# A change to a kernel

A Trainium2 kernel in raw Bass. Each change is traced through the code before it is run; then its result is given, and at the end why.

## The inputs

From the reference program:

~~~python
D_MODEL = 1024
BATCH = 1
SEQ = 512
DEPTH = 2
CHUNK = 64
Q_BLOCK = 128
N_MIXERS = 2
DIFF_HEADS = 8
DIFF_HEAD_DIM = D_MODEL // (2 * DIFF_HEADS)
SB_HEADS = 16
SB_HEAD_DIM = D_MODEL // SB_HEADS
N_GROUPS = 4
EXPERTS_PER_GROUP = 8
N_EXPERTS = N_GROUPS * EXPERTS_PER_GROUP
TOP_K = 2
EXPERT_HIDDEN = D_MODEL // 2
MOE_BLOCK = 128
RMS_EPS = 1e-6
SUBLN_EPS = 1e-5
MEM_LEN = 256
EPS = 1e-6
GLA_HEADS = 4
GLA_DV = 96
GLA_DK = 48
GLA_QK = GLA_HEADS * GLA_DK
GLA_WIDTH = GLA_HEADS * GLA_DV
GLA_GATE_RANK = 16
GLA_TAU = 16.0
GLA_CHUNK = 64
CONV_WIDTH = 256
CONV_K = 3
MLA_HEADS = 6
MLA_NOPE = 64
MLA_ROPE = 32
MLA_V = 64
MLA_Q_RANK = 256
MLA_KV_RANK = 256
MLA_WIDTH = MLA_HEADS * MLA_V
ROPE_BASE = 10000.0
D_MIX = GLA_WIDTH + CONV_WIDTH + MLA_WIDTH
MEM_HEADS = 4
MEM_HEAD_DIM = 128
MEM_INNER = MEM_HEADS * MEM_HEAD_DIM
IN_WIDTH = sum(IN_SPLITS)
_drawn_inputs = setup_inputs
def setup_inputs(seed=0):
    out = dict(first_inputs(seed))
    for name, value in second_inputs(seed + 1).items():
        if name != "x":
            out[name + "_2"] = value
    return out
def setup_inputs(seed=0):
    import zlib
    import numpy as np
    out = dict(_drawn_inputs(seed))
    spreads = {}
    factors = {'norm1_g': 3.373,
     'diff_lambda_k1': 8.0,
     'diff_lambda_q2': 8.0,
     'diff_subln_g': 3.934,
     'router_group_b': 5.185,
     'router_expert_b': 3.932,
     'gla_b_gate_2': 8.0,
     'gla_norm_2': 5.772,
     'mla_q_norm_2': 8.0,
     'mla_kv_norm_2': 8.0,
     'norm_xattn_2': 8.0,
     'norm_mem_2': 8.0,
     'norm_final_2': 2.826}
    for name, (base, spread) in spreads.items():
        noise = np.random.default_rng([zlib.crc32(name.encode()), seed]).standard_normal(out[name].shape)
        drawn = base * np.exp(spread * noise) if base else spread * noise
        out[name] = __import__('jax').numpy.asarray(drawn.astype(out[name].dtype))
    for name, factor in factors.items():
        out[name] = (out[name] * factor).astype(out[name].dtype)
    return out
~~~

## The kernel

This version passes the check below. Parts that the changes do not touch are left out, as marked.

~~~python
import math
from contextlib import ExitStack
import numpy as np
import concourse.bass as bass
from concourse import mybir
F32 = mybir.dt.float32
F32R = mybir.dt.float32r
I32 = mybir.dt.int32
ALU = mybir.AluOpType
ACT = mybir.ActivationFunctionType
AX = mybir.AxisListType.X
P = 128
D = 1024
S = 512
T = S // P
KD = D // P
DEPTH = 2
BANK = 512
# ... lines 19 to 26 left out
HD = 64
GROUPS = 4
PER_GROUP = 8
EXPERTS = GROUPS * PER_GROUP
# ... lines 31 to 37 left out
TABLE = MAX_BLOCKS + 4
MEM = 256
MT = MEM // P
GH, GDK, GDV, CHUNK = 4, 48, 96, 64
# ... lines 42 to 55 left out
UNITS = {("qkv", 0): 3 * D // BANK, ("qkv", 1): 3 * D // BANK, ("attn_out", 0): D // BANK,
         ("project", 0): len(IN_CHUNKS), ("project", 1): len(IN_CHUNKS), ("mix_out", 0): D // BANK, ("mix_out", 1): D // BANK}
def shape_constants():
    p = np.arange(P)[:, None]
    c = np.arange(P)[None, :]
    same = (p // CHUNK) == (c // CHUNK)
    u = np.arange(S)[None, :] - (S - P)
    parts = {
        "ident": (p == c),
        "alibi": np.where(np.floor_divide(u, CHUNK) <= p // CHUNK, -np.abs(p - u), NEG),
        "before": (p < c),
        "room": np.zeros((P, P)),
        "ones": np.ones((P, P)),
        "gla_cum": -1.0 / 16 * (same & (p <= c)),
# ... lines 70 to 85 left out
    at, n = {}, 0
    for name, a in parts.items():
        at[name] = (n, a.shape[1])
# ... lines 89 to 93 left out
        self.kind, self.arg, self.fill, self.load, self.turn, self.residual = kind, arg, fill, load, turn, residual
        self.scaled, self.grouped, self.tiles_before = scaled, grouped, tiles_before
# ... lines 96 to 120 left out
    at, fills = 0, {}
# ... lines 122 to 136 left out
def gla_fill(stage, what, h, part=0):
# ... lines 138 to 157 left out
def plan_stages():
    kinds = []
    for layer in range(DEPTH):
# ... lines 161 to 166 left out
    kinds += [("final", 0)]
    for layer in range(DEPTH):
        kinds += [("norm", ("mix", layer)), ("project", layer), ("latent_up", layer), ("latent", layer),
                  ("gla", layer), ("conv", layer), ("mtrans", layer), ("mix_out", layer),
                  ("norm", ("xattn", layer)), ("xq", layer),
                  ("xattn", layer), ("xtrans", layer), ("x_out", layer)]
# ... lines 173 to 179 stand in the diff
    }
    readers = {
        "diff": [diff_fills()["mod", g] for g in range(1, MOD_GROUPS) for _ in range(MOD_CHUNKS)], "attn_out": [6, 7],
# ... lines 183 to 186 left out
    plan, last_reader, fill, seen, residual, updates, scaled, grouped, tiles = [], [], 0, {}, None, 0, 0, 0, 0
    for kind, arg in kinds:
# ... lines 189 to 204 left out
        if kind in ("attn_out", "mix_out", "x_out"):
            residual = ("fills", fill)
        if kind in ("combine", "final"):
# ... lines 208 to 211 left out
def build_program(nc, x, c, norm1_g, norm2_g, ada_w, ada_b, diff_w_in, diff_w_out,
# ... lines 213 to 220 left out
    plan, last_reader = plan_stages()
    ctx = ExitStack()
    with ctx:
        def sbuf(name, shape, dtype=F32):
            return ctx.enter_context(nc.sbuf_tensor(name, shape, dtype))
        def semaphore(name):
            return ctx.enter_context(nc.semaphore(name))
# ... lines 228 to 231 left out
        XN, XN_R = twofold("normed_by_token", [P, T, D])
        HT, HT_R = twofold("normed_by_feature", [P, KD, S])
# ... lines 234 to 237 left out
        SCR, SCR_R = twofold("scratch", [P, 6144])
# ... lines 239 to 241 left out
        PS = ctx.enter_context(nc.psum_tensor("banks", [P, BANKS, BANK], F32))
# ... lines 243 to 246 left out
        def const(name):
            a, n = table_at[name]
            return CON[:, a:a + n]
        ident = const("ident")
        ones = const("ones")
# ... lines 252 to 262 left out
        RW = sbuf("router_weights", [P, KD, GROUPS + EXPERTS])
        RB = sbuf("router_bias", [P, GROUPS + EXPERTS])
        WTS = sbuf("expert_weights", [P, 2, T])
        TABI = sbuf("slot_table", [P, 2, TABLE], I32)
        CTRL = sbuf("block_experts", [1, MAX_BLOCKS + 8], I32)
        ROWS_IN = sbuf("block_rows_in", [P, 1], I32)
# ... lines 269 to 278 left out
        at = table_at["alibi"][0]
        CWT = CON[:, at:at + 3 * CW].rearrange("p (j n) -> p j n", j=3)
        RG = sbuf("rank_gains", [P, 2, 2])
        xn_d = nc.dram_tensor("xn_rows", [S, D], F32, kind="Internal").ap()
# ... lines 283 to 292 left out
        def full_wait(eng, n):
            eng.wait_ge(bank_full[n % BANKS], n // BANKS + 1)
        def drained_wait(eng, n):
            eng.wait_ge(bank_drained[n % BANKS], n // BANKS + 1)
        def free_wait(eng, n):
            if n >= BANKS:
                eng.wait_ge(bank_drained[n % BANKS], n // BANKS)
        def loaded_wait(eng, u):
            eng.wait_ge(slot_loaded[u % SLOTS], 16 * (u // SLOTS + 1))
        def bank(n):
            return PS[:, n % BANKS, :]
        def slot(u, width, k=KD):
            return RING[:, u % SLOTS, 0:k * width].rearrange("p (k n) -> p k n", k=k)
        def residual_wait(eng, stage, t=None):
# ... lines 307 to 321 left out
        xn_ready = semaphore("xn_ready")
# ... lines 323 to 345 left out
        o_full = semaphore("o_full")
# ... lines 347 to 352 stand in the diff
        assigned = semaphore("assigned")
        one_hots = semaphore("one_hots")
        blocks_ready = semaphore("blocks_ready")
        xn_stored = semaphore("xn_stored")
# ... lines 357 to 404 left out
        XG = SCR[:, 0:512]
# ... lines 406 to 415 left out
        xn_halves = xn_d.rearrange("s (h n) -> (s h) n", h=2)
# ... lines 417 to 484 left out
        at = 0
        for name, dims in (("logits", (T, 36)), ("gmax", (T,)), ("gshift", (T, 4)), ("gexp", (T, 4)), ("gsum", (T,)),
                           ("gweight", (T,)), ("gfirst", (T, 4)), ("gtop", (T,)), ("group", (T, 4)),
                           ("masked", (T, 4, 8)), ("elogits", (T, 8)), ("top1", (T,)), ("first1", (T, 8)), ("mark1", (T,)),
                           ("hot1", (T, 8)), ("rest", (T, 8)), ("top2", (T,)), ("first2", (T, 8)), ("mark2", (T,)),
                           ("hot2", (T, 8)), ("gap", (T,)), ("gapexp", (T,)), ("total", (T,)), ("share", (T,)),
                           ("assign1", (T, 32)), ("assign2", (T, 32)), ("assigned", (T, 32)), ("rank", (T, 32)),
                           ("count", (32,)), ("nblocks", (32,)), ("upto", (32,)), ("first", (32,)), ("over", (T, 32)),
# ... lines 493 to 499 stand in the diff
                v = v.rearrange("p (a b) -> p a b", a=dims[0])
# ... lines 501 to 503 left out
            at += size
# ... lines 505 to 510 stand in the diff
                return X, T, COLS[:, 1, :], COLS[:, 0, :]
            if which == "first2":
                return X, T, COLS[:, 3, :], COLS[:, 2, :]
            return X, T, GCOL[:, {"mix": 4, "xattn": 6}[which] + layer, :], None
        def lane_columns(stage, k):
            if stage.arg[0] == "first2":
# ... lines 517 to 578 left out
        def rounded_slot(u, width):
            return RING_R[:, (u % SLOTS) * SLOT:(u % SLOTS) * SLOT + KD * width].rearrange("p (k n) -> p k n", k=KD)
# ... lines 581 to 586 stand in the diff
            def bias_row(g):
                layer, cols = mod_group(g)
# ... lines 589 to 595 left out
            def load_early(stage, units):
                for i in units:
                    width, k, src = whole_loads(stage)[i]
                    u = stage.load + 2 * i
# ... lines 600 to 607 stand in the diff
                    for q, part in quarters:
                        columns, row = MODC[:, q, :], mod_d[layer, part * D:(part + 1) * D]
# ... lines 610 to 627 left out
                if stage.kind == "attn_out":
                    if layer:
                        drained_wait(sp, plan[[p.kind for p in plan].index("route")].fill)
                    by_lane = RW.rearrange("p (h k) n -> p h k n", h=2)
                    with nc.allow_non_contiguous_dma(reason="narrow router weights"):
                        for h in range(2):
                            rows = slice(BANK * h, BANK * (h + 1))
                            sp.dma_start(by_lane[:, h, :, 0:GROUPS], router_group_w[layer][rows].rearrange("(p k) n -> p k n", p=P)).then_inc(router_in, 16)
                            sp.dma_start(by_lane[:, h, :, GROUPS:], router_expert_w[layer][rows].rearrange("(p k) n -> p k n", p=P)).then_inc(router_in, 16)
                    sp.dma_start(RB[:, 0:GROUPS], router_group_b[layer].partition_broadcast(P)).then_inc(router_in, 16)
                    sp.dma_start(RB[:, GROUPS:], router_expert_b[layer].rearrange("g e -> (g e)").partition_broadcast(P)).then_inc(router_in, 16)
# ... lines 639 to 688 left out
                if stage.kind == "attn_out":
                    if layer == 0:
                        full_wait(sp, stage_of("diff", 0).fill + len(diff_fills()) - 1)
# ... lines 692 to 700 left out
                if stage.kind == "experts":
# ... lines 702 to 711 left out
                    for n in range(2 * PARTS):
                        if n < 2 * SLOTS and n % 2 == 0:
# ... lines 714 to 719 stand in the diff
                            sp.wait_ge(xn_stored, 16 * T * (layer + 1))
                        sp.dma_start(part_at(n, 4 if n % PARTS < 4 else 2), expert_parts(n // PARTS)[n % PARTS]).then_inc(s.loaded[n], 16)
# ... lines 722 to 731 left out
        def _(pe):
            def fill_done(last, n):
                last.then_inc(bank_full[n % BANKS], 1)
            pe.wait_ge(inputs_in, 16 * N_FIRST)
            for stage in plan:
# ... lines 737 to 739 left out
                def mod_bias(n, g):
                    pe.wait_ge(bias_row_in, 16 * (g + 1))
                    for m in range(MOD_CHUNKS):
                        pe.matmul(bank(n)[32 * m:32 * (m + 1), :], ones[0:1, 0:32], MOD_BIAS[:, m * BANK:(m + 1) * BANK], start=True, stop=False, skip_group_check=True)
                def mod_unit(n, i, w):
                    for k in range(2):
                        for m in range(MOD_CHUNKS):
# ... lines 747 to 752 stand in the diff
                        n = f0 + k
                        if stage.arg == ("first1", 0) and k == KD - 1:
                            pe.wait_ge(dve_prepared, 1)
                            mod_bias(plan[0].fill, 0)
# ... lines 757 to 760 left out
                        free_wait(pe, n)
                        for t in range(tiles):
                            if k == 0 and stage.arg[0] in UNSCALED:
                                residual_wait(pe, stage, t)
                            elif k == 0:
                                pe.wait_ge(xn_ready, stage.tiles_before + t + 1)
# ... lines 767 to 772 stand in the diff
                    return rounded_slot(u0 + 2 * i + 1, unit_width(stage, i)), rounded_slot(u0 + 2 * i, unit_width(stage, i))
                def chunk_ready(k):
                    pe.wait_ge(chunk_high, stage.splits_before + k + 1)
                    pe.wait_ge(chunk_low, stage.splits_before + k + 1)
                def split_fill(n, out_ap, left, right):
                    free_wait(pe, n)
# ... lines 779 to 797 left out
                if stage.kind == "xq":
                    w = slot(u0, BANK)
                    loaded_wait(pe, u0)
                    for j in range(XH):
                        n = f0 + j
                        free_wait(pe, n)
# ... lines 804 to 808 left out
                if stage.kind == "xkv":
                    turned_at = f0 - 1 - KD // 2
                    pe.wait_ge(memory_in, 48 * (layer + 1))
                    for j in range(XH):
                        n = f0 + j
                        free_wait(pe, n)
# ... lines 815 to 825 left out
                if stage.kind == "diff":
# ... lines 827 to 829 left out
                    for what, s in diff_order():
# ... lines 831 to 845 left out
                        rows = slice(i * P, (i + 1) * P)
# ... lines 847 to 859 left out
                if stage.kind == "stick":
                    for n in range(f0 - BANKS, f0):
                        drained_wait(pe, n)
                    for r in range(STICK_STEPS + STICK_AHEAD + 1):
                        if r < STICK_STEPS:
# ... lines 865 to 867 left out
                            for m in range(2):
                                rows = slice(HD * m, HD * (m + 1))
# ... lines 870 to 891 left out
                if stage.kind in ("otrans", "mtrans", "xtrans"):
# ... lines 893 to 899 left out
                    for c in range(XH if stage.kind == "xtrans" else KD):
                        n = f0 + c
                        free_wait(pe, n)
# ... lines 903 to 915 left out
                elif stage.kind in ("attn_out", "mix_out", "x_out"):
                    chunks = XH if stage.kind == "x_out" else KD
                    w = [slot(u0, D, XH)[:, :, h * BANK:(h + 1) * BANK] if stage.kind == "x_out" else slot(u0 + h, BANK) for h in range(2)]
                    for t in range(T):
                        for half in range(2):
                            n = f0 + 2 * t + half
                            free_wait(pe, n)
                            if t == 0:
                                loaded_wait(pe, u0 + (0 if stage.kind == "x_out" else half))
                            for k in range(chunks):
                                if n == f0:
                                    if stage.kind == "attn_out" and layer == 1:
                                        pe.wait_ge(o_drained, k + 1)
                                    else:
                                        drained_wait(pe, f0 - chunks + k)
# ... lines 931 to 963 stand in the diff
                        last = pe.matmul(bank(f_slots)[:, 0:TABLE], RT("places")[:, j, :], RT("blocks")[:, j, :], start=j == 0, stop=j == 2 * T - 1)
                    fill_done(last, f_slots)
                if stage.kind == "experts":
# ... lines 967 to 975 left out
                    pe.wait_ge(s.gathered, 16)
                    rows_by_feature()
                    with pe.Fori(0, n_pairs) as b:
                        for i in range(2):
# ... lines 980 to 990 left out
                            pe.wait_ge(s.gathered, 32 * b + (16 * i + 32))
# ... lines 992 to 1087 left out
                if stage.kind == "gla":
# ... lines 1089 to 1121 left out
                    def outputs(h, n):
# ... lines 1123 to 1125 left out
                        for t in range(T):
                            cols = slice(t * GDV, (t + 1) * GDV)
                            last = pe.matmul(bank(n)[:, cols], GAT(h)[:, t, :], PR[:, t, C_GV + h * GDV:C_GV + (h + 1) * GDV], start=True, stop=False, skip_group_check=True)
                            for half in range(2):
                                if 2 * t + half:
                                    rows = slice(CHUNK * half, CHUNK * (half + 1))
# ... lines 1132 to 1134 left out
                    for h in range(GH):
                        for part in range(2):
                            n = gla_fill(stage, "update", h, part)
                            free_wait(pe, n)
                            for j in range(part, 7, 2):
                                rows = slice(CHUNK * part, CHUNK * (part + 1))
# ... lines 1141 to 1168 left out
        def _(act):
            own = [0]
            def settle(instruction):
                own[0] += 1
                instruction.then_inc(act_done, 1)
                act.wait_ge(act_done, own[0])
            def drained(instruction, n):
                instruction.then_inc(bank_drained[n % BANKS], 1)
# ... lines 1177 to 1202 left out
            for stage in plan:
# ... lines 1204 to 1212 left out
                def memory_out():
                    before = [p for p in plan[:plan.index(stage)] if p.kind == "xkv"][-1]
                    for t in range(MT):
                        n = before.fill + XH + t
                        full_wait(act, n)
                        drained(act.copy(MEM_V[:, t, :], bank(n)), n)
                    for n in range(before.fill, before.fill + XH + MT):
                        drained_wait(act, n)
                    act.dma_start(memory_d[before.arg], MEM_OUT).then_inc(memory_stored, 16)
# ... lines 1222 to 1227 left out
                if stage.kind == "final" or stage.kind == "norm" and stage.arg[0] not in UNSCALED:
                    squares(stage)
                if stage.kind == "final" and layer == 0:
# ... lines 1231 to 1240 stand in the diff
                        memory_out()
                    if stage.arg == ("first1", 0):
                        act.wait_ge(dve_prepared, 2)
                    for k in range(KD):
                        n = f0 + k
                        if k % 2 == 0:
                            full_wait(act, n)
                            bias = 0.0 if shift is None else shift[:, k:k + 1]
                            drained(act.activation(HT[:, k, 0:tiles * P], bank(n)[:, 0:tiles * P], ACT.Identity, bias=bias, scale=gain[:, k:k + 1]), n)
                        if product_after(stage):
                            drained_wait(act, n)
                            act.copy(HT_HIGH[:, k, :], HT[:, k, :]).then_inc(chunk_high, 1)
                    if stage.arg[0] in UNSCALED:
                        squares(stage)
                if stage.kind == "qkv":
                    for j in range(8):
# ... lines 1257 to 1259 left out
                        drained(act.mul(QT[:, j, :], bank(f0 + j), HD ** -0.5), f0 + j)
# ... lines 1261 to 1264 left out
                    for j in range(0, 8, 2):
# ... lines 1266 to 1269 left out
                        drained(act.copy(V[:, j % T, (j // T) * BANK:(j // T + 1) * BANK], bank(n)), n)
                if stage.kind == "diff":
                    made = {what_s: f0 + n for what_s, n in diff_fills().items()}
                    steps = DIFF_HEADS * T
                    for r in range(steps + AHEAD + 1):
                        s = r - AHEAD
                        if 0 <= s < steps:
# ... lines 1277 to 1280 left out
                            drained(act.copy(AT(s)[:, 0:L], bank(n)[:, 0:L]), n)
# ... lines 1282 to 1293 left out
                if stage.kind == "stick":
                    for r in range(STICK_STEPS + STICK_AHEAD + 2):
                        if r < STICK_STEPS:
# ... lines 1297 to 1302 left out
                            act.activation(FAIL[r % 3][:, :, S - L:S], stick_scores(r), ACT.Sigmoid, scale=-1.0).then_inc(fail_ready, 1)
# ... lines 1304 to 1307 left out
                        if 0 <= s < STICK_STEPS:
# ... lines 1309 to 1312 left out
                            act.copy(A_TURNED[s % 2][:, 0:L], STICK_TURNED[:, 0:L]).then_inc(a_copied, 1)
                        s = r - STICK_AHEAD - 2
                        if s >= 0 and s % T == T - 1:
                            c = s // T
                            act.wait_ge(o_full, s + 1)
                            act.copy(HT[:, c, :], PS[:, 6 + c % 2, :]).then_inc(o_drained, 1)
                if stage.kind == "otrans":
                    for n in range(f0 - BANKS, f0):
                        drained_wait(act, n)
                    for t in range(T):
                        act.activation(HT[:, 2 * t:2 * t + 2, :].rearrange("p a n -> p (a n)"), XN[:, t, :], ACT.Square).then_inc(squares_ready, 1)
                    for i in range(2):
                        unit_high(product_after(stage), i)
                if stage.kind == "latent_up":
                    for j in range(2 * T):
# ... lines 1328 to 1332 left out
                        drained(act.copy(VM[:, t, h:h + 3, :], kv[:, :, NOPE:]), n)
                if stage.kind in ("otrans", "mtrans", "xtrans"):
                    for c in range(XH if stage.kind == "xtrans" else KD):
                        n = f0 + c
                        if c % 2 == 0:
                            full_wait(act, n)
                            scale = SUBG[:, 1:2] if stage.kind == "otrans" else 1.0
                            drained(act.activation(HT[:, c, :], bank(n), ACT.Identity, scale=scale), n)
                        if product_after(stage):
# ... lines 1342 to 1354 stand in the diff
                        drained(last, n)
                if stage.kind == "experts":
# ... lines 1357 to 1360 left out
                    with act.Fori(0, n_pairs) as b:
                        for i in range(2):
# ... lines 1363 to 1365 left out
                            act.copy(HIDT.rearrange("p j h s -> p (j h s)"), PS[:, 3, 0:2 * P]).then_inc(s.hidden_ready, 1)
                            act.wait_ge(s.used, 2 * PARTS * b + (PARTS * i + 6))
                            act.wait_ge(s.y_free, 2 * b + (i + 1))
                            act.copy(YB, PS[:, 4, :]).then_inc(s.y_out, 1)
                    act.drain().then_inc(expert_banks_over, 1)
                if stage.kind == "combine":
                    act.wait_ge(expert_banks_over, 2 * (layer + 1))
                    act.wait_ge(experts_over, layer + 1)
                    for t in range(T):
                        for j in range(2):
                            act.dma_start(Y2[j][:, t, :], y_d[j * S + t * P:j * S + (t + 1) * P, :]).then_inc(rows_back[t], 16)
# ... lines 1377 to 1379 left out
                    before = plan[plan.index(stage) - 1]
                    for j in range(XH):
                        full_wait(act, before.fill + j)
                        drained(act.copy(MEM_K[:, j, :], bank(before.fill + j)[:, 0:MEM]), before.fill + j)
# ... lines 1384 to 1488 left out
        def _(pool):
            own = [0]
            def settle(instruction):
                own[0] += 1
                instruction.then_inc(pool_done, 1)
                pool.wait_ge(pool_done, own[0])
# ... lines 1495 to 1510 left out
            for stage in plan:
# ... lines 1512 to 1524 left out
                if stage.kind == "norm" and stage.arg == ("first1", 0):
                    drained_wait(pool, plan[0].fill)
                    store_group(0)
                if stage.kind == "diff":
                    for g in range(1, MOD_GROUPS):
                        drained_wait(pool, stage.fill + diff_fills()["mod", g])
# ... lines 1531 to 1543 left out
                if stage.kind == "gla":
                    for n in range(stage.fill - BANKS, stage.fill):
                        drained_wait(pool, n)
                    pool.memset(GLT[0:32, :], 1.0).then_inc(pool_cleared, 1)
                    pool.memset(SCR[:, 3616:3616 + 2 * BANK], 0.0).then_inc(pool_cleared, 1)
                    pool.wait_ge(group_sums, 2 + stage.turn)
# ... lines 1550 to 1569 stand in the diff
                    pool.tensor_copy(TICK[:, :], TABI[:, 0, 0:1]).then_inc(s.carried, 1)
                    with pool.Fori(0, n_pairs) as b:
                        for i in range(2):
                            pool.wait_ge(s.scattered, 32 * b + (16 * i + 16))
                            pool.tensor_copy(ROWS_OUT[:, :], TABI[:, 1, bass.ds(2 * b + i, 1)]).then_inc(s.out_listed, 1)
                            pool.sem_inc(s.y_free, 1)
# ... lines 1576 to 1582 stand in the diff
                            pool.wait_ge(s.y_out, 2 * b + (i + 2))
                            pool.wait_ge(s.out_listed, 2 * b + (i + 1))
                            pool.wait_ge(s.carried, 4 * b + (2 * i + 2))
                            pool.tensor_copy(TICK[:, :], TABI[:, 0, bass.ds(2 * b + (i + 4), 1)]).then_inc(s.carried, 1)
                            pool.indirect_dma_start(out=y_halves, out_offset=bass.IndirectOffsetOnAxis(ap=ROWS_OUT[:, 0:1], axis=0), in_=YB, in_offset=None,
                                                    bounds_check=4 * S - 1, oob_is_err=False).then_inc(s.scattered, 16)
                    pool.wait_ge(s.scattered, 32 * n_pairs + 16)
                    pool.wait_ge(s.gathered, 32 * n_pairs + 32)
                    pool.wait_ge(s.carried, 4 * n_pairs + 1)
                    pool.tensor_copy(TICK[:, :], TABI[:, 0, bass.ds(n_pairs, 1)]).then_inc(experts_over, 1)
        @block.vector
        def _(dve):
            own = [0]
            def settle(instruction):
                own[0] += 1
                instruction.then_inc(dve_done, 1)
                dve.wait_ge(dve_done, own[0])
            def drained(instruction, n):
                instruction.then_inc(bank_drained[n % BANKS], 1)
# ... lines 1602 to 1607 left out
            def chunk_low_half(product, k):
                dve.wait_ge(chunk_high, product.splits_before + k + 1)
                dve.tensor_tensor(HT_LOW[:, k, :], HT[:, k, :], HT_HIGH[:, k, :].bitcast(F32), ALU.subtract).then_inc(chunk_low, 1)
# ... lines 1611 to 1615 left out
            dve.tensor_copy(CB, CCOL[:, 2, :].unsqueeze(2).to_broadcast([P, KD, 32])).then_inc(dve_prepared, 1)
            for stage in plan:
# ... lines 1618 to 1625 left out
                if stage.kind == "norm" and stage.arg == ("first2", 0):
                    dve.wait_ge(mod_columns_in, 64)
                    settle(shift_and_gain(0, 2))
                if stage.kind == "norm":
                    src, tiles, gain, shift = gains(stage)
                    if stage.arg[0] not in UNSCALED:
                        dve.wait_ge(rstd_ready, stage.scaled + 1)
                        for t in range(tiles):
                            dve.tensor_scalar(XN[:, t, :], src[:, t, :], RSTD[:, t:t + 1], None, ALU.mult).then_inc(xn_ready, 1)
                    product = product_after(stage)
                    if stage.arg == ("first1", 0):
                        full_wait(dve, plan[0].fill)
                        drained(dve.tensor_copy(MOD_ROW[0], bank(plan[0].fill)), plan[0].fill)
# ... lines 1639 to 1644 left out
                    for k in range(1, KD, 2):
# ... lines 1646 to 1650 left out
                        else:
                            drained(dve.tensor_scalar(dst, src_ap, gain[:, k:k + 1], shift[:, k:k + 1], ALU.mult, ALU.add), n)
# ... lines 1653 to 1747 left out
                if stage.kind in ("otrans", "mtrans", "xtrans"):
                    for c in range(1, XH if stage.kind == "xtrans" else KD, 2):
                        n = f0 + c
                        full_wait(dve, n)
                        if stage.kind == "otrans":
                            drained(dve.tensor_scalar(HT[:, c, :], bank(n), SUBG[:, 1:2], None, ALU.mult), n)
                        else:
                            drained(dve.tensor_copy(HT[:, c, :], bank(n)), n)
# ... lines 1756 to 1760 left out
                if stage.kind in ("attn_out", "mix_out", "x_out"):
                    if stage.kind == "attn_out":
                        dve.wait_ge(mod_gates_in, 32 * (layer + 1))
                    for t in range(T):
                        for half in range(2):
# ... lines 1766 to 1768 left out
                            if stage.kind == "attn_out":
                                gated_y = SCR[:, 5120 + half * BANK:5120 + (half + 1) * BANK]
                                settle(dve.tensor_tensor(gated_y, bank(n), GB[:, 0, cols], ALU.mult))
                                drained(dve.tensor_tensor(X[:, t, cols], X[:, t, cols], gated_y, ALU.add), n)
                                if (t, half) == (1, 1):
                                    dve.wait_ge(rstd_ready, stage.scaled)
                                    for m in range(MT):
                                        dve.tensor_scalar(MEMT[:, m, :], MEMT[:, m, :], RSTD[:, MEM_AT + m:MEM_AT + m + 1], None, ALU.mult).then_inc(xn_ready, 1)
                            else:
                                drained(dve.tensor_tensor(X[:, t, cols], X[:, t, cols], bank(n), ALU.add), n)
                if stage.kind == "route":
                    def over(name, n, inner=None):
                        v = RT(name).unsqueeze(2)
                        return v.to_broadcast([P, T, n])
                    def first_of(values, top, hot, mark, n):
                        rev = const("rev")[:, 0:n].unsqueeze(1).to_broadcast([P, T, n])
                        settle(dve.tensor_tensor(RT(hot[0]), values, over(top, n), ALU.is_ge))
                        settle(dve.tensor_tensor(RT(hot[0]), RT(hot[0]), rev, ALU.mult))
# ... lines 1787 to 1795 stand in the diff
                    first_of(group_logits, "gmax", ("gfirst", "group"), "gtop", GROUPS)
                    settle(dve.tensor_tensor(RT("masked"), logits[:, :, GROUPS:].rearrange("p t (g e) -> p t g e", g=GROUPS),
                                             RT("group").unsqueeze(3).to_broadcast([P, T, GROUPS, PER_GROUP]), ALU.mult))
# ... lines 1799 to 1809 left out
                    dve.tensor_tensor(RT("assigned"), RT("assign1"), RT("assign2"), ALU.add).then_inc(assigned, 1)
# ... lines 1811 to 1813 left out
                    dve.wait_ge(pair_exp, layer + 1)
                    settle(dve.tensor_scalar_add(RT("total"), RT("gapexp"), 1.0))
# ... lines 1816 to 1825 stand in the diff
                        settle(dve.tensor_scalar_add(to, to, -ROUNDER))
                    settle(dve.tensor_scalar_add(RT("nblocks"), RT("count"), -1.0))
                    whole_blocks(RT("nblocks"), RT("nblocks"))
                    settle(dve.tensor_scalar_max(RT("nblocks"), RT("nblocks"), 0.0))
                    settle(dve.tensor_tensor_scan(RT("upto"), ones[:, 0:EXPERTS], RT("nblocks"), 0.0, ALU.mult, ALU.add))
# ... lines 1831 to 1847 left out
                    last.then_inc(one_hots, 1)
                    upto, past, pairs = RT("upto")[0:1, :], RT("past")[0:1], RT("pairs")[0:1, :]
# ... lines 1850 to 1852 left out
                    settle(dve.tensor_scalar_min(RT("expert")[0:1, :], RT("expert")[0:1, :], float(EXPERTS - 1)))
                    dve.tensor_copy(CTRL[0:1, 1:1 + EXPERTS], const("iota")[0:1, 0:EXPERTS])
                    dve.tensor_copy(CTRL[0:1, 1 + EXPERTS:1 + MAX_BLOCKS], RT("expert")[0:1, :])
                    settle(dve.tensor_scalar(pairs, upto[:, EXPERTS - 1:EXPERTS], 0.5, MIN_PAIRS + 0.25, ALU.mult, ALU.add))
                    settle(dve.tensor_scalar_add(pairs, pairs, ROUNDER))
# ... lines 1858 to 1864 stand in the diff
                    drained(dve.scalar_tensor_tensor(RT("target"), raw, -1.0, RT("empty"), ALU.add, ALU.add), f_slots)
                    drained_wait(dve, f_slots)
                    settle(dve.tensor_scalar(RT("source"), RT("target"), S - 0.5, -float(S), ALU.is_gt, ALU.mult))
                    settle(dve.tensor_tensor(RT("source"), RT("source"), RT("target"), ALU.add))
                    half = const("second_half").to_broadcast([P, TABLE])
                    dve.scalar_tensor_tensor(TABI[:, 0, :], RT("source"), 2.0, half, ALU.mult, ALU.add)
                    dve.scalar_tensor_tensor(TABI[:, 1, :], RT("target"), 2.0, half, ALU.mult, ALU.add).then_inc(blocks_ready, 1)
                if stage.kind == "experts":
# ... lines 1873 to 1881 left out
                    dve.tensor_tensor(XGT, XGT, shifts_at, ALU.add).then_inc(s.rows_ready, 1)
                    with dve.Fori(0, n_pairs) as b:
                        for i in range(2):
# ... lines 1885 to 1896 left out
                            dve.tensor_tensor(XGT, XGT, shifts_at, ALU.add).then_inc(s.rows_ready, 1)
                    dve.drain().then_inc(expert_banks_over, 1)
                if stage.kind == "combine":
                    for t in range(T):
# ... lines 1901 to 1905 left out
                        dve.tensor_tensor(X[:, t, :], X[:, t, :], y1, ALU.add).then_inc(residual_written, 1)
# ... lines 1907 to 2114 left out
~~~

## The check

Each version is built for the chip and then run in the instruction-level simulator with its race detector on. The run must end, and the outputs must be finite and agree with the reference within bounds. A version can fail by a data race, a semaphore race, a deadlock, NaN or inf, wrong values, a read of memory that it has not written, or a refusal by the build. The simulator fills memory that was never written with NaN and refuses most reads of bytes that still belong to an earlier tile.

## Change 1, to the kernel above

~~~diff
--- before.py
+++ after.py
@@ -173,7 +173,7 @@
     kinds += [("final", 1)]
     fills = {
         "mod": 1, "norm": KD, "qkv": 24, "diff": len(diff_fills()), "stick": 0, "otrans": KD,
-        "attn_out": 8, "memory": 0, "route": 3 + KD // 2, "experts": 0, "combine": 0, "final": 0,
+        "attn_out": 8, "memory": 0, "route": 4 + KD // 2, "experts": 0, "combine": 0, "final": 0,
         "project": len(project_fills()), "latent_up": 4 * T, "latent": MH * (2 + 3 * T),
         "gla": 8 + GH * 6, "conv": 2, "mtrans": KD, "mix_out": 8,
         "xq": XH, "xkv": XH + MT, "xattn": 3 * XH * T, "xtrans": XH, "x_out": 8,
@@ -347,6 +347,7 @@
         o_drained = semaphore("o_drained")
         router_in = semaphore("router_in")
         group_shift = semaphore("group_shift")
+        even_logits_out = semaphore("even_logits_out")
         group_exp = semaphore("group_exp")
         pair_diff = semaphore("pair_diff")
         pair_exp = semaphore("pair_exp")
@@ -493,7 +494,7 @@
                            ("place", (T, 32)), ("blockof", (T, 32)), ("picked", (T, 32)), ("places_of", (2, T)),
                            ("blocks_of", (2, T)), ("places", (2 * T, P)), ("blocks", (2 * T, TABLE)), ("empty", (TABLE,)),
                            ("target", (TABLE,)), ("source", (TABLE,)), ("past", (MORE_BLOCKS, 32)), ("expert", (MORE_BLOCKS,)),
-                           ("pairs", (1,))):
+                           ("pairs", (1,)), ("by_feature", (S,))):
             size = math.prod(dims)
             v = SCR[:, at:at + size]
             if len(dims) == 2:
@@ -505,6 +506,8 @@
         assert at <= 6144
         def RT(name):
             return ROUTE[name]
+        OUTS = GROUPS + EXPERTS
+        HALF_ROWS = [slice(HD * m, HD * m + OUTS) for m in range(2)]
         def gains(stage):
             which, layer = stage.arg
             if which == "first1":
@@ -581,6 +584,8 @@
         def product_after(stage, steps=1):
             after = [p for p in plan[plan.index(stage):] if p.kind != "memory"][steps]
             return after if after.units else None
+        def stage_of(kind, layer):
+            return next(stage for stage in plan if (stage.kind, stage.arg) == (kind, layer))
         block = ctx.enter_context(nc.Block())
         @block.sync
         def _(sp):
@@ -600,8 +605,6 @@
                     full_wait(sp, last_reader[u - SLOTS])
                     sp.dma_start(slot(u, width, k), src).then_inc(slot_loaded[u % SLOTS], 16)
                     loaded_early.add(u)
-            def stage_of(kind, layer):
-                return next(stage for stage in plan if (stage.kind, stage.arg) == (kind, layer))
             for stage in plan:
                 layer = stage.arg
                 def modulation_columns(layer, quarters):
@@ -714,6 +717,10 @@
                             u = next(u for u in range(stage.load - SLOTS, stage.load) if u % SLOTS == n // 2)
                             full_wait(sp, last_reader[u])
                         if n == 2 * SLOTS:
+                            normed = stage_of("norm", ("first2", layer))
+                            for t in range(T):
+                                sp.wait_ge(xn_ready, normed.tiles_before + t + 1)
+                                sp.dma_start(xn_d[t * P:(t + 1) * P, :], XN[:, t, :]).then_inc(xn_stored, 16)
                             full_wait(sp, stage_of("route", layer).fill)
                             drained_wait(sp, stage_of("route", layer).fill)
                         if n == 2 * SLOTS + 2:
@@ -747,6 +754,16 @@
                             last = pe.matmul(bank(n)[32 * m:32 * (m + 1), :], CB[:, 2 * i + k, :], w[:, k, m * BANK:(m + 1) * BANK],
                                              start=False, stop=i == MOD_CHUNKS - 1 and k == 1, skip_group_check=True)
                     return last
+                def logit_products(route, m):
+                    n = route.fill
+                    if m == 0:
+                        free_wait(pe, n)
+                        pe.wait_ge(router_in, 96 * (route.arg + 1))
+                    for k in (2 * m, 2 * m + 1):
+                        drained_wait(pe, n - KD + k)
+                    for k in (2 * m, 2 * m + 1):
+                        last = pe.matmul(bank(n)[HALF_ROWS[k % 2], :], RW[:, k, :], HT[:, k, :], start=m == 0, stop=m == KD // 2 - 1, skip_group_check=True)
+                    return last
                 if stage.kind == "norm":
                     _, tiles, _, _ = gains(stage)
                     for k in range(KD):
@@ -767,6 +784,8 @@
                             rows = X if stage.arg[0] in UNSCALED else XN
                             last = pe.transpose(bank(n)[:, t * P:(t + 1) * P], rows[:, t, lane_columns(stage, k)], ident)
                         fill_done(last, n)
+                        if stage.arg[0] == "first2" and k % 2 and k > 1:
+                            logit_products(stage_of("route", stage.arg[1]), k // 2 - 1)
                 def unit_ready(i):
                     loaded_wait(pe, u0 + 2 * i + 1)
                     pe.wait_ge(unit_low, stage.units_before + i + 1)
@@ -931,33 +950,35 @@
                                 last = pe.matmul(bank(n), HT[:, k, t * P:(t + 1) * P], w[half][:, k, :], start=k == 0, stop=k == chunks - 1)
                             fill_done(last, n)
                 if stage.kind == "route":
-                    free_wait(pe, f0)
-                    pe.wait_ge(router_in, 96 * (layer + 1))
-                    for k in range(KD):
-                        drained_wait(pe, f0 - KD + k)
-                    for t in range(T):
-                        for k in range(KD):
-                            last = pe.matmul(bank(f0)[:, t * 36:t * 36 + 36], HT[:, k, t * P:(t + 1) * P], RW[:, k, :], start=k == 0, stop=k == KD - 1)
-                    fill_done(last, f0)
+                    fill_done(logit_products(stage, KD // 2 - 1), f0)
                     free_wait(pe, f0 + 1)
+                    pe.wait_ge(even_logits_out, layer + 1)
+                    drained_wait(pe, f0)
+                    for m, rows in enumerate(HALF_ROWS):
+                        for t in range(T):
+                            last = pe.matmul(bank(f0 + 1)[:, t * OUTS:(t + 1) * OUTS], RT("by_feature")[rows, t * P:(t + 1) * P], ident[rows, rows],
+                                             start=m == 0, stop=m == 1, skip_group_check=True)
+                    fill_done(last, f0 + 1)
+                    ranks = bank(f0 + 2)[:, 0:(T + 1) * EXPERTS]
+                    free_wait(pe, f0 + 2)
                     pe.wait_ge(assigned, layer + 1)
                     a = RT("assigned")
                     for t in range(T):
-                        for j in range(t + 1):
-                            pe.matmul(bank(f0 + 1)[:, t * EXPERTS:(t + 1) * EXPERTS], const("before") if j == t else ones, a[:, j, :], start=j == 0, stop=j == t)
-                    for t in range(T):
-                        last = pe.matmul(bank(f0 + 1)[:, T * EXPERTS:(T + 1) * EXPERTS], ones, a[:, t, :], start=t == 0, stop=t == T - 1)
-                    fill_done(last, f0 + 1)
+                        later = ranks[:, (t + 1) * EXPERTS:].rearrange("p (t n) -> p t n", n=EXPERTS)
+                        pe.matmul(later, ones, a[:, t, :].unsqueeze(1).to_broadcast([P, T - t, EXPERTS]), start=t == 0, stop=t == T - 1, skip_group_check=True)
+                    pe.matmul(ranks[:, 0:EXPERTS], const("before"), a[:, 0, :], start=True, stop=True, skip_group_check=True)
+                    last = pe.matmul(ranks[:, EXPERTS:T * EXPERTS].rearrange("p (t n) -> p t n", n=EXPERTS), const("before"), a[:, 1:, :], start=False, stop=True, skip_group_check=True)
+                    fill_done(last, f0 + 2)
                     pe.wait_ge(xn_ready, stage.tiles_before - T)
                     for m in range(KD // 2):
-                        n = f0 + 2 + m
+                        n = f0 + 3 + m
                         free_wait(pe, n)
                         for k in (2 * m, 2 * m + 1):
                             for t in range(MT):
                                 at = MEM * (k % 2) + t * P
                                 last = pe.transpose(bank(n)[:, at:at + P], MEMT[:, t, k:D:KD], ident)
                         fill_done(last, n)
-                    f_slots = f0 + 2 + KD // 2
+                    f_slots = f0 + 3 + KD // 2
                     free_wait(pe, f_slots)
                     pe.wait_ge(one_hots, layer + 1)
                     for j in range(2 * T):
@@ -1231,10 +1252,6 @@
                     memory_out()
                 if stage.kind == "norm":
                     _, tiles, gain, shift = gains(stage)
-                    if stage.arg[0] == "first2":
-                        for t in range(T):
-                            act.wait_ge(xn_ready, stage.tiles_before + t + 1)
-                            act.dma_start(xn_d[t * P:(t + 1) * P, :], XN[:, t, :]).then_inc(xn_stored, 16)
                     if product_after(stage):
                         unit_high(product_after(stage), 0)
                     if stage.arg == ("first1", 1):
@@ -1342,13 +1359,15 @@
                             drained_wait(act, n)
                             act.copy(HT_HIGH[:, c, :], HT[:, c, :]).then_inc(chunk_high, 1)
                 if stage.kind == "route":
+                    full_wait(act, f0)
+                    act.copy(RT("by_feature")[HALF_ROWS[0], :], bank(f0)[HALF_ROWS[0], :]).then_inc(even_logits_out, 1)
                     act.wait_ge(group_shift, layer + 1)
                     act.activation(RT("gexp"), RT("gshift"), ACT.Exp).then_inc(group_exp, 1)
                     act.wait_ge(pair_diff, layer + 1)
                     act.activation(RT("gapexp"), RT("gap"), ACT.Exp).then_inc(pair_exp, 1)
                     act.wait_ge(late_inputs_in, 16 * N_LATE)
                     for m in range(KD // 2):
-                        n = f0 + 2 + m
+                        n = f0 + 3 + m
                         full_wait(act, n)
                         for k in (2 * m, 2 * m + 1):
                             last = act.activation(MEMHT[:, k, :], bank(n)[:, MEM * (k % 2):MEM * (k % 2 + 1)], ACT.Identity, scale=GCOL[:, 8 + layer, k:k + 1])
@@ -1550,20 +1569,19 @@
                     rstd(T * GH, GDV, 1e-6, group_rstd)
                 if stage.kind == "experts":
                     s = blocks[layer]
+                    pool.wait_ge(xn_stored, 16 * T * (layer + 1))
+                    pool.wait_ge(one_hots, layer + 1)
+                    settle(pool.memset(XG, 0.0))
+                    def gather(rows=ROWS_IN[:, 0:1]):
+                        pool.indirect_dma_start(out=XG, out_offset=None, in_=xn_halves, in_offset=bass.IndirectOffsetOnAxis(ap=rows, axis=0),
+                                                bounds_check=2 * S - 1, oob_is_err=False).then_inc(s.gathered, 16)
                     pool.wait_ge(blocks_ready, layer + 1)
-                    pool.wait_ge(xn_stored, 16 * T * (layer + 1))
+                    gather(TABI[:, 0, 0:1])
                     n_pairs = pool.value_load(CTRL[0:1, 0:1], min_val=MIN_PAIRS, max_val=MAX_PAIRS)
-                    settle(pool.memset(XG, 0.0))
-                    def gather():
-                        pool.indirect_dma_start(out=XG, out_offset=None, in_=xn_halves, in_offset=bass.IndirectOffsetOnAxis(ap=ROWS_IN[:, 0:1], axis=0),
-                                                bounds_check=2 * S - 1, oob_is_err=False).then_inc(s.gathered, 16)
-                    pool.tensor_copy(ROWS_IN[:, :], TABI[:, 0, 0:1]).then_inc(s.in_listed, 1)
-                    pool.wait_ge(s.in_listed, 1)
-                    gather()
                     pool.wait_ge(s.gathered, 16)
                     pool.wait_ge(s.rows_turned, 1)
                     pool.tensor_copy(ROWS_IN[:, :], TABI[:, 0, 1:2]).then_inc(s.in_listed, 1)
-                    pool.wait_ge(s.in_listed, 2)
+                    pool.wait_ge(s.in_listed, 1)
                     gather()
                     pool.dma_start(TICK[:, :], TABI[:, 0, 0:1]).then_inc(s.scattered, 16)
                     pool.wait_ge(s.scattered, 16)
@@ -1576,7 +1594,7 @@
                             pool.wait_ge(s.gathered, 32 * b + (16 * i + 32))
                             pool.tensor_copy(ROWS_IN[:, :], TABI[:, 0, bass.ds(2 * b + (i + 2), 1)]).then_inc(s.in_listed, 1)
                             pool.wait_ge(s.rows_turned, 2 * b + (i + 2))
-                            pool.wait_ge(s.in_listed, 2 * b + (i + 3))
+                            pool.wait_ge(s.in_listed, 2 * b + (i + 2))
                             pool.wait_ge(s.carried, 4 * b + (2 * i + 1))
                             pool.tensor_copy(TICK[:, :], TABI[:, 1, bass.ds(2 * b + (i + 3), 1)]).then_inc(s.carried, 1)
                             gather()
@@ -1787,9 +1805,11 @@
                         settle(dve.reduce_max(RT(mark), RT(hot[0]), AX))
                         settle(dve.tensor_tensor(RT(hot[1]), RT(hot[0]), over(mark, n), ALU.is_equal))
                     full_wait(dve, f0)
+                    drained(dve.tensor_copy(RT("by_feature")[HALF_ROWS[1], :], bank(f0)[HALF_ROWS[1], :]), f0)
+                    full_wait(dve, f0 + 1)
                     logits = RT("logits")
-                    drained(dve.tensor_tensor(logits, bank(f0)[:, 0:T * 36].rearrange("p (t n) -> p t n", t=T), RB[:, :].unsqueeze(1).to_broadcast([P, T, 36]), ALU.add), f0)
-                    drained_wait(dve, f0)
+                    drained(dve.tensor_tensor(logits, bank(f0 + 1)[:, 0:T * 36].rearrange("p (t n) -> p t n", t=T), RB[:, :].unsqueeze(1).to_broadcast([P, T, 36]), ALU.add), f0 + 1)
+                    drained_wait(dve, f0 + 1)
                     group_logits = logits[:, :, 0:GROUPS]
                     settle(dve.reduce_max(RT("gmax"), group_logits, AX))
                     dve.tensor_tensor(RT("gshift"), group_logits, over("gmax", GROUPS), ALU.subtract).then_inc(group_shift, 1)
@@ -1816,10 +1836,10 @@
                     settle(dve.reciprocal(RT("share"), RT("total")))
                     settle(dve.tensor_tensor(WTS[:, 0, :], RT("share"), RT("gweight"), ALU.mult))
                     settle(dve.tensor_tensor(WTS[:, 1, :], WTS[:, 0, :], RT("gapexp"), ALU.mult))
-                    full_wait(dve, f0 + 1)
-                    dve.tensor_copy(RT("rank"), bank(f0 + 1)[:, 0:T * EXPERTS].rearrange("p (t n) -> p t n", t=T))
-                    drained(dve.tensor_copy(RT("count"), bank(f0 + 1)[:, T * EXPERTS:(T + 1) * EXPERTS]), f0 + 1)
-                    drained_wait(dve, f0 + 1)
+                    full_wait(dve, f0 + 2)
+                    dve.tensor_copy(RT("rank"), bank(f0 + 2)[:, 0:T * EXPERTS].rearrange("p (t n) -> p t n", t=T))
+                    drained(dve.tensor_copy(RT("count"), bank(f0 + 2)[:, T * EXPERTS:(T + 1) * EXPERTS]), f0 + 2)
+                    drained_wait(dve, f0 + 2)
                     def whole_blocks(to, rows):
                         settle(dve.tensor_scalar(to, rows, 1.0 / ROWS, (1 - ROWS) / (2.0 * ROWS), ALU.mult, ALU.add))
                         settle(dve.tensor_scalar_add(to, to, ROUNDER))
@@ -1858,7 +1878,7 @@
                     settle(dve.tensor_scalar_add(pairs, pairs, -ROUNDER))
                     dve.tensor_scalar_add(CTRL[0:1, MAX_BLOCKS + 1:MAX_BLOCKS + 2], pairs, -1.0)
                     settle(dve.tensor_copy(CTRL[0:1, 0:1], pairs))
-                    f_slots = f0 + 2 + KD // 2
+                    f_slots = f0 + 3 + KD // 2
                     full_wait(dve, f_slots)
                     raw = bank(f_slots)[:, 0:TABLE]
                     settle(dve.tensor_scalar(RT("empty"), raw, 0.0, BIG, ALU.is_equal, ALU.mult))
~~~

### Trace

1. The diff in order.
 - Fill counts: route grows from 3+4 to 4+4 banks.
 - New semaphore `even_logits_out`.
 - New scratch entry `by_feature` of S=512 floats; `OUTS`=36; `HALF_ROWS` = rows 0:36 and 64:100.
 - `stage_of` moves to the outer scope.
 - SP takes the `xn_d` stores under `n == 2 * SLOTS`; ACT loses them.
 - PE gains `logit_products`, called in the first2 norm at k=3, 5, 7 and in route.
 - PE route: a turning step into bank f0+1, ranks now in f0+2 with new matmuls, memory fills at f0+3.., slots at f0+7.
 - ACT copies even rows out and shifts its memory fills to f0+3.
 - Pool: waits reordered, first gather straight from `TABI`, `in_listed` counts one lower.
 - DVE copies odd rows, takes logits from f0+1, ranks from f0+2, slots from f0+7.

2. Fills. Route now uses f0 (products), f0+1 (turned logits), f0+2 (ranks), f0+3..f0+6 (memory), f0+7 (slots), eight in all: 4+KD//2 = 8. PE, ACT and DVE agree on f0+3+m and f0+7. This closes.

3. `logit_products` timing. With n=route.fill, `drained_wait(pe, n - KD + k)` names the norm's own fills; the old route used the same f0-KD+k. At norm k=3 the call has m=0 and waits for fills 0 and 1, already filled by PE. Calls at k=5 and 7 take m=1 and 2; route takes m=3 with chunks 6 and 7. Could PE wait on something behind itself? ACT drains even chunks and DVE odd ones from banks already filled, so no cycle shows.

4. `logit_products` bits. Output `bank(n)[HALF_ROWS[k % 2], :]` is 36 rows by 512 fp32, one bank exactly. At m=0, k=0 starts rows 0:36 (quadrants 0 and 1) and k=1 starts rows 64:100 (quadrants 2 and 3). The Trainium skill's PSUM page says a starting matmul clears bits over the whole bank but only on quadrants it writes, so the second start leaves the first half's bits alone. Later m add in both halves. Even chunks end in the lower half, odd ones in the upper. This closes.

5. Writers of `by_feature`. ACT copies rows 0:36 after `full_wait(act, f0)` and increments `even_logits_out`; DVE copies rows 64:100 and increments bank_drained. These are different quadrants of one bank, which do not collide. PE waits for `even_logits_out` at layer+1 and `drained_wait(pe, f0)`. Could f0's bank be reused before ACT is done reading? PE itself waits for `even_logits_out` before going on, so no. The scratch total has left-out terms; `assert at <= 6144` bounds it.

6. The turning step. The code is `for m, rows in enumerate(HALF_ROWS)` outside, `for t in range(T)` inside, with `start=m == 0`. Output columns are t*36:(t+1)*36 of bank f0+1, over all 128 partitions. `ident[rows, rows]` at 64:100 is the 36-wide identity, on the same partitions as `by_feature[rows]`, so operands match. Does the sum of both halves form in the bank? By hand:
 - m=0, t=0: start clears the bank's bits, writes columns 0:36, sets them.
 - m=0, t=1: start clears every bit again, including 0:36; writes 36:72.
 - m=0, t=2: clears again; writes 72:108.
 - m=0, t=3: clears again; writes 108:144. Only 108:144 remain set.
 - m=1, t=0: no start, bits of 0:36 are clear, so it overwrites instead of adding. t=1 and t=2 do the same.
 - m=1, t=3: bits set, so it adds.
 Tokens 0..383 therefore get logits from odd chunks only; tokens 384..511 get both. `skip_group_check=True` drops a check, not the clearing.

7. Also here, m=0 uses array rows from 0 and m=1 rows from 64, both into the same bank and quadrants, with no wait between t=3 of m=0 and t=0 of m=1. The PSUM page warns that different row tiles may not access one bank at once. Whether the simulator reports this between two PE instructions is not shown; it stays possible.

8. Ranks. `later` for t=0 starts columns 32:160; t=1 adds to 64:160, t=2 to 96:160, t=3 to 128:160. Prefix counts are right at this point: column group 1 holds tile 0, group 4 the total. Then `ranks[:, 0:EXPERTS]` with `start=True` clears the bits of the whole bank; data stay. The last matmul into 32:128 has `start=False`, so it meets clear bits and overwrites the prefixes. Group 4 keeps the count. Tiles 1..3 lose the earlier tiles' counts, so assignments to one expert in different tiles can take the same place. This is a second fault of the same kind.

9. Store move. SP waits `xn_ready` per tile before each `xn_d` store, then `xn_stored` rises by 16*T per layer as before. Pool waits for 16*T*(layer+1) before the gather. SP's preceding `full_wait` on a past reader does not depend on these stores as printed.

10. Pool. `settle(pool.memset(XG, 0.0))` moves after `one_hots`. XG is scratch 0:512, covering `logits` up to part of `first2`. Are these still used? After `one_hots` the printed DVE lines touch `upto`, `past`, `pairs`, `expert`, `target`, `source`, `empty`, all beyond 524. The first gather reads `TABI[:, 0, 0:1]` after `blocks_ready`. `in_listed` in the loop: one copy before, so trip b=0, i=0 makes 2, and the wait is 2; b=0, i=1 waits 3. The counts agree.

11. Weighing. Steps 6 and 8 occur on every schedule: finite logits from half the features for three tiles choose wrong experts and weights, and the ranks mislay rows. Colliding places may also add up in the slot table, though the gather is bounds-checked. The row-tile overlap of step 7 is a possible earlier report as a bank conflict. The forecast is wrong outputs.

Verdict before the run: it gives wrong values (chance of passing: 12 in 100).

### Result

The version failed with a data race.

~~~text
PsumBankConflict: PSUM bank conflict (core 0): PE WRITE(banks) and the earlier PE WRITE(banks) both use PSUM bank 7, partitions 0-31, and nothing orders them: the earlier instruction is PE instruction #1316 and engine PE is only synchronized with PE instructions through #1312. PSUM collision: two Tensor Engine matmuls from different row tiles (stationary operands at SBUF partitions 0 and 64, tiling mode 64x128) write the same PSUM bank quadrant (partitions 0-127 and 0-127) without ordering. The PE array runs different row tiles of one tiling mode concurrently; on trn2 this is NRT error 1004 (PSUM_COLLISION) at 4 or more fp32 columns per matmul and silently wrong sums at 1-2 columns.
Prior Instruction I-2236 :  PE Matmult out=[dt.float32@banks_set+3692:[[4096, 128], [1, 36]]] in=[dt.float32@constants_set:[[2179, 36], [1, 36]], dt.float32@scratch_set+4253:[[6144, 36], [1, 128]]] start_tensor_calc=True stop_tensor_calc=False tile_size=(64, 128) tile_position=(0, 0) 
Current Instruction I-2237 :  PE Matmult out=[dt.float32@banks_set+3584:[[4096, 128], [1, 36]]] in=[dt.float32@constants_set+139520:[[2179, 36], [1, 36]], dt.float32@scratch_set+397085:[[6144, 36], [1, 128]]] start_tensor_calc=False stop_tensor_calc=True tile_size=(64, 128) tile_position=(64, 0) 
~~~

## Trying a fix

Step 7 found it: instructions I-2236 (row 0, column 108, t=3) and I-2237 (row 64, column 0) write bank 7 unordered. A completion wait must part the halves. Starting only once mends step 6's cleared bits; dropping the second start in `ranks` mends step 8's.

~~~diff
--- before.py
+++ after.py
@@ -349,4 +349,5 @@
         group_shift = semaphore("group_shift")
         even_logits_out = semaphore("even_logits_out")
+        even_logits_turned = semaphore("even_logits_turned")
         group_exp = semaphore("group_exp")
         pair_diff = semaphore("pair_diff")
@@ -958,5 +959,8 @@
                         for t in range(T):
                             last = pe.matmul(bank(f0 + 1)[:, t * OUTS:(t + 1) * OUTS], RT("by_feature")[rows, t * P:(t + 1) * P], ident[rows, rows],
-                                             start=m == 0, stop=m == 1, skip_group_check=True)
+                                             start=m == 0 and t == 0, stop=m == 1, skip_group_check=True)
+                        if m == 0:
+                            last.then_inc(even_logits_turned, 1)
+                            pe.wait_ge(even_logits_turned, layer + 1)
                     fill_done(last, f0 + 1)
                     ranks = bank(f0 + 2)[:, 0:(T + 1) * EXPERTS]
@@ -967,5 +971,5 @@
                         later = ranks[:, (t + 1) * EXPERTS:].rearrange("p (t n) -> p t n", n=EXPERTS)
                         pe.matmul(later, ones, a[:, t, :].unsqueeze(1).to_broadcast([P, T - t, EXPERTS]), start=t == 0, stop=t == T - 1, skip_group_check=True)
-                    pe.matmul(ranks[:, 0:EXPERTS], const("before"), a[:, 0, :], start=True, stop=True, skip_group_check=True)
+                    pe.matmul(ranks[:, 0:EXPERTS], const("before"), a[:, 0, :], start=False, stop=True, skip_group_check=True)
                     last = pe.matmul(ranks[:, EXPERTS:T * EXPERTS].rearrange("p (t n) -> p t n", n=EXPERTS), const("before"), a[:, 1:, :], start=False, stop=True, skip_group_check=True)
                     fill_done(last, f0 + 2)
~~~

The last lower-row matmul increments the new semaphore once per layer, so PE waits until all four have landed before row tile 64 starts. One start clears bank f0+1; clear columns are overwritten and set ones added. Columns 0:32 of `ranks` are still clear, so they are overwritten while the prefixes stay. Risks are the semaphore total and a hidden race in the moved stores or the Pool prologue; neither shows in the printed lines. Chance of passing: 82 in 100.

The patched version passed the check.

The pass confirms that one completion wait between the halves ends the conflict, and that the added semaphore fits. The wait cures the fault, though the patched version was not run on a chip. It gives up any overlap of the two row tiles in the turning step. A separate bank for each half would order them less, but the two halves would then no longer add up in PSUM: that form needs one more fill and an addition on another engine. Neither change of a `start` flag was tested alone, so the pass does not prove that either was needed.

## Why change 1 failed

The rule is in the message and on the Trainium skill's PSUM page: different row tiles of one tiling mode may not write one bank and quadrant at once, and software must order them. Queue order and disjoint columns are not enough. Before the change, the logits contracted all 128 partitions in one row tile, and each group finished before the next one started.

The fault is real on trn2: the page measured error 1004 at 4 or more fp32 columns per matmul, and 36 are written here.

The trace in hindsight. Step 7 found the cause, then left the point "possible" because the checker's view of two PE instructions was not shown. Step 11 ranked it below wrong values. The printed check runs a race detector and fails a version by a data race, and the result counts this bank conflict as one. The loop puts m=0, t=3 directly before m=1, t=0 on every schedule, and the conflict is met before any output can be compared, so step 11's order was wrong.

Steps 6 and 8 hold by the PSUM page's clearing rule, but their wrong values were not seen in a run. The patched version has neither: the turning step clears its bank once, and the rank groups keep their prefixes because `ranks[:, 0:EXPERTS]` no longer starts.

Step 5 left the scratch total to the assert. The message's offsets put `by_feature` at 3869 to 4380, which is inside 6144. Step 10's counts (524, and `in_listed` 2 then 3) recount correctly.

To carry over. When a change splits a contraction into partition halves, note the start partition of each stationary operand. Two row tiles of one tiling mode that write one PSUM bank and quadrant, adding or not, need an order between them, even on one engine's queue and in disjoint columns.
